# A change to a kernel

A Trainium2 kernel in raw Bass. Each change is traced through the code before it is run; then its result is given, and at the end why.

## The inputs

From the reference program:

~~~python
D_MODEL = 1024
BATCH = 1
SEQ = 256
DEPTH = 2
N_MIXERS = 2
N_POOL_LAYERS = (DEPTH + 1) // 2
N_ATTN_LAYERS = DEPTH // 2
ALPHA = (2.0 * DEPTH) ** 0.25
BETA = (8.0 * DEPTH) ** -0.25
LN_EPS = 1e-5
POOL_WINDOWS = (2, 4, 8, 16)
N_GROUPS = len(POOL_WINDOWS)
GROUP_W = D_MODEL // N_GROUPS
HEAD_DIM = 64
N_HEADS = D_MODEL // (2 * HEAD_DIM)
V_DIM = 2 * HEAD_DIM
D_ATTN = N_HEADS * V_DIM
Q_BLOCK = 128
NUM_BUCKETS = 32
MAX_EXACT = NUM_BUCKETS // 2
MAX_DISTANCE = 128
D_FF = ((int(math.ceil(8 * D_MODEL / 3)) + 255) // 256) * 256
DEPTH_2 = 1
N_HEADS_A = 8
N_HEADS_B = 8
D_A = N_HEADS_A * HEAD_DIM
D_B = N_HEADS_B * HEAD_DIM
N_IDX_HEADS = 8
IDX_DIM = 64
D_RNN = 512
N_RNN_BLOCKS = 8
RNN_BLOCK = D_RNN // N_RNN_BLOCKS
CONV_WIDTH = 4
LRU_C = 8.0
D_FF_2 = 4 * D_MODEL
MOBA_BLOCK = 256
MOBA_TOPK = 3
DSA_MAX_TOPK = 256
N_BUCKETS = 32
N_BRANCHES = 3
N_ATTN_HEADS = N_HEADS_A + N_HEADS_B
EPS = 1e-6
NEG = -1e30
D_IN = sum(IN_SPLITS)
_drawn_inputs = setup_inputs
def setup_inputs(seed=0):
    out = dict(first_inputs(seed))
    for name, value in second_inputs(seed + 1).items():
        if name != "x":
            out[name + "_2"] = value
    return out
def setup_inputs(seed=0):
    import zlib
    import numpy as np
    out = dict(_drawn_inputs(seed))
    spreads = {}
    factors = {'pool_scale': 4.373, 'subln_g': 5.042, 'b_r_2': 8.0, 'b_i_2': 6.576}
    for name, (base, spread) in spreads.items():
        noise = np.random.default_rng([zlib.crc32(name.encode()), seed]).standard_normal(out[name].shape)
        drawn = base * np.exp(spread * noise) if base else spread * noise
        out[name] = __import__('jax').numpy.asarray(drawn.astype(out[name].dtype))
    for name, factor in factors.items():
        out[name] = (out[name] * factor).astype(out[name].dtype)
    return out
~~~

## The kernel

This version passes the check below. Parts that the changes do not touch are left out, as marked.

~~~python
import math
from contextlib import ExitStack
import numpy as np
import concourse.bass as bass
from concourse import mybir
F32 = mybir.dt.float32
F32R = mybir.dt.float32r
ALU = mybir.AluOpType
ACT = mybir.ActivationFunctionType
P = 128
SEQ = 256
NT = SEQ // P
D = 1024
# ... lines 14 to 16 left out
DEPTH = 2
ALPHA = (2.0 * DEPTH) ** 0.25
LN_EPS = 1e-5
EPS = 1e-6
WINDOWS = (2, 4, 8, 16)
NG = len(WINDOWS)
REACH = max(WINDOWS)
HEADS = 8
DH = 64
# ... lines 26 to 30 left out
CT = D_RNN // P
# ... lines 32 to 35 left out
SM = DH ** -0.5
# ... lines 37 to 65 left out
U_MLP = U_WO2 + 4
U_END = U_MLP + 2 * NCH2
# ... lines 68 to 85 left out
        started += step_of(unit) is not None
        turns.append((unit, apply, score))
    assert applied == scored == started == A_END
    return turns
TURNS = mixer_turns()
# ... lines 91 to 96 stand in the diff
    COPIED[_u] = len(COPIED)
CHUNKS = [(0, 0), (0, 1), (1, 0), (1, 1), (0, 2), (1, 2)]
ROWS = {}
_row = 0
for _name, _n in (("conv_b_2", 4), ("b_r_2", 4), ("b_i_2", 4), ("lru_lambda_2", 4), ("conv_w_2", 16),
                  ("subln_g", 1)):
    ROWS[_name] = (_row, _n)
    _row += _n
NROWS = _row
# ... lines 106 to 114 left out
def pool_matrices():
    m = np.zeros((P, NG, P + REACH + P), np.float32)
    for g, w in enumerate(WINDOWS):
        full = np.zeros((SEQ, SEQ), np.float32)
        for t in range(SEQ):
            full[max(0, t + 1 - w):t + 1, t] = np.float32(1.0) / np.float32(min(t + 1, w))
        full -= np.eye(SEQ, dtype=np.float32)
# ... lines 122 to 129 left out
def build(nc, t, out):
    with ExitStack() as ctx:
        def sb(name, shape, dt=F32):
            return ctx.enter_context(nc.sbuf_tensor(name, shape, dt))
        def sem(name):
            return ctx.enter_context(nc.semaphore(name))
# ... lines 136 to 138 left out
        x = sb("x_rows", [P, NT, D])
        x_both = sb("x_both", [P, KT, 2 * SEQ], F32R)
        x_hi, x_lo = x_both[:, :, 0:SEQ], x_both[:, :, SEQ:2 * SEQ]
        table = sb("table", [P, 16, SEQ])
        gb = sb("gb", [P, 3, D])
        ident = sb("ident", [P, P])
        causal = sb("causal", [P, SEQ])
        par = sb("par", [P, NROWS])
# ... lines 147 to 150 left out
        e_lam = sb("e_lam", [P, 2])
        sub_gain = sb("sub_gain", [P, 1])
        wi_t = sb("wi_t", [KI_COLS, SEQ])[DH:KI_COLS, :]
        wi_s = sb("wi_s", [P, NT, IDX_HEADS])
        stats = sb("stats", [P, NT, 2, 6])
        mv = sb("mv", [P, NT, 2])
        vareps = sb("vareps", [P, 16])
        rstd = sb("rstd", [P, 16])
# ... lines 159 to 164 left out
        arena = sb("arena", [P, 13728])
        arena_r = sb("arena_r", [P, 6144 + 160], F32R)[:, 160:]
        def view(at, *dims):
            n = int(np.prod(dims))
            v = arena[:, at:at + n]
# ... lines 170 to 172 left out
                v = v.rearrange("p (a b c) -> p a b c", a=dims[0], b=dims[1])
            return v
        ffn_e, ffn_t, ffn_h = view(0, 512), view(512, 512), view(1024, 512)
        gate_sum, up_sum = (view(1536 + 512 * i, 2, 256) for i in range(2))
        h_hi, h_lo = ([arena_r[:, at + 1024 * j:at + 1024 * j + 512].rearrange("p (a b) -> p a b", a=2)
# ... lines 178 to 184 stand in the diff
        nbuf = view(10240, NT, D)
        v1, o1 = view(0, NT, D), view(2048, NT, D)
        qk = [view(4096 + 512 * i, 2, SEQ) for i in range(2)]
        o_hi, o_lo = (arena_r[:, 2048 * i:2048 * i + 2048].rearrange("p (h t) -> p h t", h=HEADS) for i in range(2))
        logit, prob_e, prob, prob_t = view(5120, 2, 384), view(5888, 2, 384), view(6656, 2, 384), view(7424, 2, 384)
        v_a, v_b = view(0, NT, 512), view(1024, NT, 512)
        qi, ki, dots = view(2048, 4, SEQ), view(3072, SEQ), view(3328, 2, 384)
# ... lines 192 to 194 left out
        xc, conv, yc, wri = view(9344, CT, 260), view(10384, CT, SEQ), view(11408, CT, SEQ), view(12432, 2, CT, P)
        gr, gi, ra, rt = (view(4096 + 1024 * i, CT, SEQ) for i in range(4))
        rq, gl = view(12432, CT, SEQ), view(8192, CT, SEQ)
        head_scr, sq_scr = view(10240, NT, P), view(8192, NT, D)
        merged, sig, prod = view(0, KT, SEQ), view(2048, 4, SEQ), view(3072, 4, SEQ)
        banks8 = ctx.enter_context(nc.psum_tensor("bank", [P, 8, 512], F32))
        bank = [banks8[:, i, :] for i in range(8)]
# ... lines 202 to 218 left out
        x_in = [sem(f"x_in{i}") for i in range(NT)]
        small_in = sem("small_in")
        row_in = sem("row_in")
# ... lines 222 to 228 left out
        set_done = sem("set_done")
        wri_zero = sem("wri_zero")
        pe_start = sem("pe_start")
# ... lines 232 to 234 left out
        pool_copied = sem("pool_copied")
        pool_scaled = sem("pool_scaled")
        mixed = sem("mixed")
        rows_done = sem("rows_done")
# ... lines 239 to 241 left out
        rstd_ready = sem("rstd_ready")
        ss_ready = sem("ss_ready")
# ... lines 244 to 249 left out
        psum_open = sem("psum_open")
        seeded = sem("seeded")
        scale_in = sem("scale_in")
        scale_spread = sem("scale_spread")
        scale_copied = sem("scale_copied")
# ... lines 255 to 258 left out
        small_read = sem("small_read")
# ... lines 260 to 286 left out
        yc_rounded = sem("yc_rounded")
        y_ready = sem("y_ready")
        gate_act = sem("gate_act")
        p_read = sem("p_read")
# ... lines 291 to 296 stand in the diff
            return slice(h * 512, (h + 1) * 512)
        def col(name, k=0):
            at = ROWS[name][0] + k
            return par[:, at:at + 1]
        SMALL = 16 * 4
        def cols(name, k):
            at = ROWS[name][0] + k
            return par[:, at:at + 4]
# ... lines 305 to 308 left out
        def load(eng, unit, slot, parts, waits=True):
# ... lines 310 to 319 left out
        def load_heads(eng, unit, w, q0, k0):
            dst = part(raw, unit % SLOTS, KT)
            load(eng, unit, unit % SLOTS, [(dst[:, :, h * P:(h + 1) * P], by_rows(w, 0, KT, c, P))
                                           for h, c in enumerate((q0, k0))])
        def load_ffn(eng, f, between=None):
# ... lines 325 to 345 left out
        def load_mlp(eng):
# ... lines 347 to 358 left out
            load_unit(eng, U_END - 1, by_rows(down, DFF2 // P - 2, 2, 0, D))
        @block.sync
        def _(eng):
            eng.dma_start(pool_m, t["c_pool"]).then_inc(pool_m_in, 16)
            for i in range(NT):
                eng.dma_start(x[:, i, :], t["x"][i * P:(i + 1) * P, :]).then_inc(x_in[i], 16)
# ... lines 365 to 367 left out
            def load_ln0():
                for r, name in enumerate(("ln_mix_g", "ln_mix_b")):
                    src = t[name].rearrange("a b -> (a b)")[0:D]
                    eng.dma_start(gb[:, r, :], src.partition_broadcast(P)).then_inc(ln0_in, 16)
# ... lines 372 to 398 left out
                for j in range(2):
                    load_unit(eng, U_GATE + 3 * c + j, by_rows(w, 0, KT, O_GT + b * D + of_half * 512 + j * 256, 256))
                load_unit(eng, U_GATE + 3 * c + 2,
                          by_rows(t[("w_pa_2", "w_pb_2", "w_pc_2")[b]], 0, 4, of_half * 512, 512))
# ... lines 403 to 412 stand in the diff
            return nc.tensor.matmul(*a, skip_group_check=True, **k)
        def three(out_, w, w_rest, a, a_rest, start, stop):
            mm(out_, w, a, start=start, stop=False)
            mm(out_, w, a_rest, start=False, stop=False)
            return mm(out_, w_rest, a, start=False, stop=stop)
        def project(slot, outs, hi, lo, nk=KT):
            whi, wlo = (part(w, slot, nk) for w in (w_hi, w_lo))
            for j, o in enumerate(outs):
# ... lines 421 to 424 left out
        def apart(banks, w, cols, ks, first):
            for j, b in enumerate(banks):
                for k in ks:
                    last = mm(b[:, 0:cols], w[:, k, j * P:(j + 1) * P], x_both[:, k, 0:cols],
                              start=(first and k == 0), stop=(not first and k == KT - 1))
            return last
        def project_apart(slot, banks, narrow_first=False, between=None):
            turns = [(part(w_hi, slot, KT), 2 * SEQ), (part(w_lo, slot, KT), SEQ)]
            if narrow_first:
                turns.reverse()
            for n, (w, cols) in enumerate(turns):
# ... lines 436 to 439 left out
        def first_apart(eng, unit, rounds, banks):
            whi, wlo = (part(w, unit % SLOTS, KT) for w in (w_hi, w_lo))
            eng.wait_ge(hi_done, 2 * unit + 2)
            for h in range(2):
                eng.wait_ge(x_ready, 4 * rounds + 2 * h + 2)
                apart(banks, whi, 2 * SEQ, range(4 * h, 4 * h + 4), True)
            eng.wait_ge(lo_done, unit + 1)
            return apart(banks, wlo, SEQ, range(KT), False)
        def first_project(eng, unit, rounds):
            whi, wlo = (part(w, unit % SLOTS, KT) for w in (w_hi, w_lo))
            eng.wait_ge(lo_done, unit + 1)
            for h in range(2):
                eng.wait_ge(x_ready, 4 * rounds + h + 3)
                for j, o in enumerate(two4):
# ... lines 454 to 458 left out
        def row_phase(eng, unit, rounds, begin):
            for j in range(begin, 2):
# ... lines 461 to 463 left out
                rows((unit + j) % SLOTS, acc, x_hi, x_lo, 2 * j, 2, D, False, False).then_inc(unit_done, 1)
# ... lines 465 to 483 left out
        def last_pair(eng, unit, first, second, ready=None, between=None):
# ... lines 485 to 502 left out
        def quarter_done(eng, phase, units, i, h):
            if (i, h) == (NT - 1, 1):
                eng.wait_ge(unit_done, units)
            else:
                eng.wait_ge(rows_done, 3 * phase + 2 * i + h + 1)
        acc = [[bank[0][:, :], bank[1][:, :]], [bank[2][:, :], bank[3][:, :]]]
# ... lines 509 to 541 left out
        def pe_ffn(eng, f, rounds):
# ... lines 543 to 554 left out
            def down(i, unit, slot):
                eng.wait_ge(lo_done, unit + 1)
                eng.wait_ge(h_ready, i + (f * NCH + 1))
                rows(slot, acc, h_hi[0], h_lo[0], 0, 2, D, False, False).then_inc(unit_done, 1)
# ... lines 559 to 563 left out
            eng.wait_ge(seeded, 8 + 8 * f)
# ... lines 565 to 575 left out
        def pe_mlp(eng):
# ... lines 577 to 586 left out
            def down(i, unit, slot):
                eng.wait_ge(lo_done, unit + 1)
                eng.wait_ge(m_ready, i + 1)
                rows(slot, acc, h_hi[0], h_lo[0], 0, 2, D, False, False).then_inc(unit_done, 1)
# ... lines 591 to 605 left out
            eng.wait_ge(lo_done, U_END - 1)
# ... lines 607 to 664 left out
        def pe_mixer(eng):
            score_unit = {step_of(u): u for u in range(U_QI, U_GATE)}
            for unit, apply, score_step in TURNS:
# ... lines 668 to 690 left out
                if U_VA <= unit < U_MOBA:
                    if unit == U_VA:
                        eng.wait_ge(proj_copied, COPIED[U_KI] + 1)
                        for i in range(NT):
                            last = nc.tensor.transpose(bank[5][:, IDX_HEADS * i:IDX_HEADS * (i + 1)],
                                                       wi_t[:, i * P:(i + 1) * P], ident[DH:KI_COLS, DH:KI_COLS])
# ... lines 697 to 703 left out
        def pe_gates(eng):
# ... lines 705 to 707 left out
            for m in range(2):
                for c in range(CT):
                    last = mm(bank[2 * m + c // 2][:, (c % 2) * 256:(c % 2) * 256 + 256], wri[:, m, c, :],
# ... lines 711 to 728 left out
                    eng.wait_ge(y_ready, 1)
                b = CHUNKS[c][1]
                project(unit % SLOTS, [bank[6 + j // 2][:, (j % 2) * 256:(j % 2) * 256 + 256] for j in range(4)],
                        y_hi[:, b], y_lo[:, b], nk=4).then_inc(unit_done, 1)
# ... lines 733 to 750 stand in the diff
                for k in range(KT):
                    b, o, g = bank[4 + k // 2], (k % 2) * 256, k // 2
                    last = mm(b[:, o + dst:o + dst + src.stop - src.start], x[:, i, k * P:(k + 1) * P],
# ... lines 754 to 770 stand in the diff
                        eng.wait_ge(pool_copied, g + 1)
                        if g % 2 == 0:
                            eng.wait_ge(pool_scaled, g // 2 + 1)
                    if g % 2 == 0:
                        eng.wait_ge(seeded, 2 * i + g // 2 + 1)
                    for k in range(2):
                        last = mm(acc[i][g // 2][:, (g % 2) * 256:(g % 2) * 256 + 256],
# ... lines 778 to 781 left out
            eng.wait_ge(small_read, 3)
# ... lines 783 to 788 left out
            rows(U_V % SLOTS, acc, x_hi, x_lo, 0, 2, D, True, False, (0,),
                 lambda: pe_norm(eng, V_NORM, x, ((1, 0), (1, 1))))
            eng.wait_ge(x_ready, 4 * V_NORM + 2)
            rows(U_V % SLOTS, acc, x_hi, x_lo, 0, 2, D, True, False, (1,)).then_inc(unit_done, 1)
            for j in range(1, 4):
# ... lines 794 to 796 left out
                rows((U_V + j) % SLOTS, acc, x_hi, x_lo, 2 * j, 2, D, False, j == 3).then_inc(unit_done, 1)
            def open_tile(i):
                eng.wait_ge(logits_read, HEADS - 1 + i)
                for h in range(2):
                    last = mm(acc[i][h], o_hi[:, 0, 0:P], arena_r[:, 0:512], start=True, stop=True)
                last.then_inc(psum_open, 1)
# ... lines 803 to 820 left out
            def wo_rows(j, i, between=None):
                return rows((U_WO + j) % SLOTS, acc, o_hi, o_lo, 2 * j, 2, D, False, False, (i,), between, 0)
            eng.wait_ge(lo_done, U_WO + 1)
            eng.wait_ge(seeded, 10)
# ... lines 825 to 831 left out
            eng.wait_ge(seeded, 12)
# ... lines 833 to 844 left out
            eng.wait_ge(seeded, 20)
# ... lines 846 to 852 left out
        def round_unit(eng, unit, slot, landed, fresh=False, indexer=False):
# ... lines 854 to 861 left out
            for h in range(2):
                c = slice(h * UW // 2, (h + 1) * UW // 2)
                nc.scalar.activation(w_hi[slot][:, c], raw[slot][:, c], ACT.Copy).then_inc(hi_done, 1)
        def rest_unit(eng, unit, slot, indexer=False):
# ... lines 866 to 882 left out
        def s_pair(eng, p):
            eng.wait_ge(n_turned, 4 * O_NORM + p + 1)
            nc.scalar.activation(o_hi[:, 2 * p:2 * p + 2, :], bank[7][:, :].rearrange("p (h t) -> p h t", h=2),
                                 ACT.Identity, scale=sub_gain[:, 0:1]).then_inc(x_rounded, 1)
        def s_seed_tile(eng, i, factor):
            for h in range(2):
                nc.scalar.activation(acc[i][h], x[:, i, half(h)], ACT.Copy, scale=factor).then_inc(seeded, 1)
        def s_round(eng, ev, i, h):
            count, b = quarter(ev, i, h)
            eng.wait_ge(n_turned, count)
            nc.scalar.activation(x_hi[:, 4 * h:4 * h + 4, i * P:(i + 1) * P],
                                 b[:, :].rearrange("p (k t) -> p k t", k=4), ACT.Copy).then_inc(x_rounded, 1)
        def s_rounds(eng, ev, tiles=range(NT)):
# ... lines 896 to 898 left out
        def s_seed(eng, n, factor):
            for i in range(NT):
                for h in range(2):
                    eng.wait_ge(n_ready, n + 2 * i + h + 1)
                    nc.scalar.activation(acc[i][h], x[:, i, half(h)], ACT.Copy, scale=factor).then_inc(seeded, 1)
        hidden_rows = ffn_h.rearrange("p (a b) -> p a b", a=2)
        def s_ffn(eng, f):
            u0 = U_FFN[f]
            def tanh_of(i):
                eng.wait_ge(gate_read, i + (f * NCH + 1))
                nc.scalar.activation(ffn_e.rearrange("p (a b) -> p a b", a=2), gate_sum, ACT.Tanh,
                                     scale=0.5).then_inc(tanh_done, 1)
            def round_h(i, before, buf=0):
# ... lines 912 to 914 left out
                nc.scalar.activation(h_hi[buf], hidden_rows, ACT.Copy).then_inc(h_rounded, 1)
# ... lines 916 to 934 left out
        def s_mlp(eng):
            def round_h(i, before, buf=0):
# ... lines 937 to 939 left out
                nc.scalar.activation(h_hi[buf], hidden_rows, ACT.Copy).then_inc(m_rounded, 1)
# ... lines 941 to 982 left out
        def s_copy_unit(eng, unit):
            eng.wait_ge(unit_done, unit + 1)
            both = bank[5 if unit in BANK5 else 4][:, :].rearrange("p (a b) -> p a b", a=2)
            if unit == U_KI:
                nc.scalar.activation(wi_t, bank[4][DH:KI_COLS, 0:SEQ], ACT.Copy)
                nc.scalar.activation(ki[0:DH, :], bank[4][0:DH, 0:SEQ], ACT.Copy)
                nc.scalar.activation(ki[DH:P, :], bank[4][0:DH, 0:SEQ], ACT.Copy).then_inc(proj_copied, 1)
# ... lines 990 to 998 left out
            nc.scalar.activation(dst, both, ACT.Copy).then_inc(proj_copied, 1)
# ... lines 1000 to 1033 left out
        def s_merged(eng, h):
            eng.wait_ge(merged_ready, h + 1)
            nc.scalar.activation(x_hi[:, 4 * h:4 * h + 4, :], merged[:, 4 * h:4 * h + 4, :],
                                 ACT.Identity, scale=0.5).then_inc(merged_rounded, 1)
        def s_gates(eng):
            for c in range(6):
                for j in range(3):
                    s_split(eng, U_GATE + 3 * c + j + 2)
                    if (c, j) == (0, 0):
                        eng.wait_ge(ri_ready, 1)
                        for m, o, f, k in ((0, gr, ACT.Exp, -1.0), (1, gi, ACT.Tanh, 0.5)):
                            for n in range(CT):
                                src = bank[2 * m + n // 2][:, (n % 2) * 256:(n % 2) * 256 + 256]
                                last = nc.scalar.activation(o[:, n, :], src, f, scale=k,
# ... lines 1048 to 1050 left out
                        for i in range(NT):
                            for h in range(2):
                                nc.scalar.activation(acc[i][h], x[:, i, half(h)], ACT.Copy).then_inc(seeded, 1)
                        eng.wait_ge(proj_copied, len(COPIED))
                        nc.scalar.activation(gl, yc, ACT.Square).then_inc(gelu_sq, 1)
                    if (c, j) == (1, 2):
                        eng.wait_ge(ri_sig, CT)
                        for n in range(CT):
                            nc.scalar.activation(rt[:, n, :], gr[:, n, :], ACT.Tanh, scale=lru_c[:, n:n + 1])
                            nc.scalar.activation(ra[:, n, :], gr[:, n, :], ACT.Exp, scale=lru_c[:, n:n + 1])
                            last = nc.scalar.activation(rq[:, n, :], gr[:, n, :], ACT.Exp,
                                                        scale=lru_c[:, CT + n:CT + n + 1])
                        last.then_inc(lru_act, 1)
                        eng.wait_ge(gelu_z, 1)
                        nc.scalar.activation(gl, gl, ACT.Tanh, scale=GELU_B).then_inc(gelu_t, 1)
                    if (c, j) == (2, 2):
                        eng.wait_ge(lru_u2, 1)
                        nc.scalar.activation(rt, rt, ACT.Sqrt, scale=-0.25).then_inc(lru_root, 1)
                    if (c, j) == (4, 0):
                        eng.wait_ge(yc_ready, 1)
                        nc.scalar.activation(y_hi[:, 2], yc, ACT.Copy).then_inc(yc_rounded, 1)
# ... lines 1072 to 1074 left out
                    if j < 2:
# ... lines 1076 to 1078 left out
                        nc.scalar.activation(sig[:, 2 * j:2 * j + 2, :],
                                             bank[4 + j][:, :].rearrange("p (a b) -> p a b", a=2),
                                             ACT.Tanh, scale=0.5).then_inc(gate_act, 1)
            s_merged(eng, 1)
        def s_rms(eng, n, tiles=range(NT)):
            for i in tiles:
                for h in range(2):
                    if n == 0:
                        eng.wait_ge(z_ready, 2 * i + h + 1)
                        src = x[:, i, half(h)]
                    else:
                        quarter_done(eng, 2 + n, U_MLP if n == 1 else U_END, i, h)
                        src = acc[i][h]
                    nc.scalar.activation(sq_scr[:, i, half(h)], src, ACT.Square,
# ... lines 1093 to 1123 stand in the diff
            s_ffn(eng, 0)
            eng.wait_ge(unit_done, U_V - 2)
            s_round(eng, V_NORM, 0, 0)
            s_split(eng, U_V + 1)
            s_round(eng, V_NORM, 0, 1)
            s_rounds(eng, V_NORM, (1,))
            eng.wait_ge(v_start, 1)
            nc.scalar.activation(sp[:, 2, :], sp[:, 1, :], ACT.Exp, scale=-1.0).then_inc(s_link, 1)
# ... lines 1132 to 1137 left out
            for i in range(NT):
                for h in range(2):
                    last = nc.scalar.activation(v1[:, i, h * 512:(h + 1) * 512], acc[i][h], ACT.Copy)
# ... lines 1141 to 1151 left out
            eng.wait_ge(psum_open, 2)
            s_seed_tile(eng, 0, ALPHA)
            s_softmax(eng, HEADS - 1)
            eng.wait_ge(psum_open, 3)
            s_seed_tile(eng, 1, ALPHA)
# ... lines 1157 to 1167 left out
            def scaled(i):
                eng.wait_ge(rstd_ready, 13 + i)
                for h in range(2):
                    eng.wait_ge(zg_ready, 2 * i + h + 1)
                    nc.scalar.activation(nbuf[:, i, half(h)], nbuf[:, i, half(h)], ACT.Identity,
                                         scale=rstd[:, i:i + 1]).then_inc(n_ready, 1)
# ... lines 1174 to 1183 left out
                s_split(eng, U_WO2 + j + 2)
            s_rms(eng, 1, (0,))
            s_split(eng, U_MLP + 1)
            s_rms(eng, 1, (1,))
            eng.wait_ge(unit_done, U_MLP)
# ... lines 1189 to 1194 stand in the diff
            def __call__(self, ins):
                self.n += 1
                ins.then_inc(self.s, 1)
                self.eng.wait_ge(self.s, self.n)
        V = nc.vector
        TILE_COLS = (slice(0, P), slice(P, 384))
        TABLE_COLS = (slice(P, SEQ), slice(0, SEQ))
        BACKWARDS = (slice(P - 1, None, -1), slice(SEQ - 1, None, -1))
        var_count = [0]
        def variance(out_cols, src, factor, eps):
            V.tensor_scalar(vareps[:, out_cols], src, factor, eps, ALU.mult, ALU.add).then_inc(var_ready, 1)
# ... lines 1206 to 1213 left out
        def v_pair_low(eng, p):
            eng.wait_ge(x_rounded, 4 * O_NORM + p + 1)
            h = slice(2 * p, 2 * p + 2)
            V.scalar_tensor_tensor(o_lo[:, h, :], bank[7][:, :].rearrange("p (h t) -> p h t", h=2), sub_gain[:, 0:1],
                                   o_hi[:, h, :].bitcast(F32), ALU.mult, ALU.subtract).then_inc(x_ready, 1)
        def v_statistics(eng, link, i, done):
            for h in range(2):
                done(i, h)
                ins = V.bn_stats(stats[:, i, h, :], acc[i][h])
# ... lines 1223 to 1225 left out
        def v_rows(eng, link, i, n, ready):
            for h in range(2):
                last = V.scalar_tensor_tensor(x[:, i, half(h)], acc[i][h], mv[:, i, 0:1], gb[:, 0, half(h)],
                                              ALU.subtract, ALU.mult)
            link(last)
            eng.wait_ge(rstd_ready, n)
            for h in range(2):
                V.scalar_tensor_tensor(x[:, i, half(h)], x[:, i, half(h)], rstd[:, i:i + 1], gb[:, 1, half(h)],
                                       ALU.mult, ALU.add).then_inc(ready, 1)
# ... lines 1235 to 1250 left out
        def v_merged_low(eng, h):
            eng.wait_ge(merged_rounded, h + 1)
            k = slice(4 * h, 4 * h + 4)
            V.scalar_tensor_tensor(x_lo[:, k, :], merged[:, k, :], 0.5, x_hi[:, k, :].bitcast(F32),
                                   ALU.mult, ALU.subtract).then_inc(x_ready, 2)
        def rms_variance(eng, link, n_rms, i):
            eng.wait_ge(ss_ready, 4 * n_rms + 2 * i + 2)
            link(V.tensor_tensor(sumsq[:, i, 2:3], sumsq[:, i, 0:1], sumsq[:, i, 1:2], ALU.add))
            return variance(slice(i, i + 1), sumsq[:, i, 2:3], 1.0 / D, EPS)
        def v_rms_rows(eng, i, n, row, in_psum):
            eng.wait_ge(rstd_ready, n)
            for h in range(2):
                src = acc[i][h] if in_psum else x[:, i, half(h)]
                V.scalar_tensor_tensor(nbuf[:, i, half(h)], src, rstd[:, i:i + 1], gb[:, row, half(h)],
                                       ALU.mult, ALU.mult).then_inc(n_ready, 1)
# ... lines 1266 to 1268 left out
        def v_ffn(eng, f):
# ... lines 1270 to 1273 left out
            def silu(i):
                eng.wait_ge(tanh_done, i + (f * NCH + 1))
                V.scalar_tensor_tensor(ffn_t, ffn_e, 1.0, gate_sum.rearrange("p a b -> p (a b)"), ALU.add,
                                       ALU.mult).then_inc(silu_done, 1)
# ... lines 1278 to 1318 left out
        def v_mlp(eng):
            def square(i, unit, fresh=False, final=False, b=4):
# ... lines 1321 to 1330 left out
                V.scalar_tensor_tensor(ffn_h, total, 0.0, other, ALU.max, ALU.mult).then_inc(sq_done, 1)
# ... lines 1332 to 1357 left out
        def v_logits(eng, link, a):
# ... lines 1359 to 1365 left out
            for m in range(2):
                slot = a if a < A_MOBA else 8 + 2 * (a - A_MOBA) + m if a < A_DSA else 2 * (a - A_DSA) + m
                for i in range(NT):
                    c = TILE_COLS[i]
                    src = logit[:, m, c] if a >= A_DSA else bank[2 * (a % 2) + m][:, c]
                    last = V.tensor_tensor_reduce(logit[:, m, c], src, table[:, slot, BACKWARDS[i]], -SM, 3e38,
                                                  ALU.add, ALU.min, nmax[:, m, i:i + 1])
            last.then_inc(logits_read, 1)
        def v_probs(eng, link, a):
# ... lines 1375 to 1378 left out
            if a < A_MOBA:
                link(V.tensor_scalar(rz[:, 1, :], rz[:, 1, :], neg_lam[:, 0:1], None, ALU.mult))
            for m in range(1 if a < A_MOBA else 2):
                for i, c in enumerate(TILE_COLS):
                    last = V.tensor_scalar(prob[:, m, c], prob_e[:, m, c], rz[:, m, i:i + 1], None, ALU.mult)
            if a < A_MOBA:
                link(last)
                for i, c in enumerate(TILE_COLS):
                    last = V.scalar_tensor_tensor(prob[:, 0, c], prob_e[:, 1, c], rz[:, 1, i:i + 1], prob[:, 0, c],
                                                  ALU.mult, ALU.add)
            last.then_inc(prob_ready, 1)
        def v_out_step(eng, a):
            if a < A_MOBA:
                eng.wait_ge(applied, a + 1)
                V.tensor_copy(o1[:, :, a * VD:(a + 1) * VD],
                              bank[5][:, 0:SEQ].rearrange("p (a b) -> p a b", a=2)).then_inc(o_copied, 1)
            else:
                b, pr = (a - A_MOBA) // 4, (a - A_MOBA) % 4
                eng.wait_ge(o_squared, a + 1)
                V.tensor_tensor(y_lo[:, b, pr, :], bank[5][:, 0:SEQ], y_hi[:, b, pr, :].bitcast(F32),
                                ALU.subtract).then_inc(o_copied, 1)
        def v_dots(eng, link, g):
            for m in range(2):
                eng.wait_ge(dots_relu, 2 * g + m + 1)
                for i, c in enumerate(TILE_COLS):
                    w = wi_s[:, i, 2 * g + m:2 * g + m + 1]
                    if g == 0 and m == 0:
                        last = V.tensor_scalar(score[:, c], dots[:, m, c], w, None, ALU.mult)
                    else:
                        last = V.scalar_tensor_tensor(score[:, c], dots[:, m, c], w, score[:, c], ALU.mult, ALU.add)
                last.then_inc(dots_used, 1)
                eng.wait_ge(dots_used, 2 * g + m + 1)
            if g == 3:
                eng.wait_ge(causal_in, 16)
                for i, c in enumerate(TILE_COLS):
                    last = V.scalar_tensor_tensor(work[:, c], score[:, c], IDX_SCALE, causal[:, TABLE_COLS[i]],
                                                  ALU.mult, ALU.add)
                link(last)
        def v_topk_round(eng, link):
            for i, c in enumerate(TILE_COLS):
                last = V.max(top8[:, i, :], work[:, c])
            link(last)
            for i, c in enumerate(TILE_COLS):
                last = V.match_replace(work[:, c], top8[:, i, :], work[:, c], TAKEN)
# ... lines 1423 to 1429 stand in the diff
                ins = V.scalar_tensor_tensor(o, xc[:, n, tap:tap + 256], col("conv_w_2", 4 * tap + n), o,
                                             ALU.mult, ALU.add)
                if tap:
                    link(ins)
            ins.then_inc(conv_ready, 1)
        def v_mixer(eng, link):
            for unit, apply, score_step in TURNS:
# ... lines 1437 to 1447 left out
                if unit == U_MOBA - 2 + TOPK // 8:
                    link(V.tensor_scalar(chosen, work, -2e38, NEG, ALU.is_gt, ALU.mult))
# ... lines 1450 to 1453 left out
        def v_gates(eng, link):
            for c in range(6):
                half, b = CHUNKS[c]
                for j in range(3):
# ... lines 1458 to 1463 left out
                    if (c, j) == (1, 1):
                        eng.wait_ge(gelu_sq, 1)
                        link(V.tensor_scalar(gl, gl, GELU_A, 1.0, ALU.mult, ALU.add))
                        V.tensor_tensor(gl, gl, yc, ALU.mult).then_inc(gelu_z, 1)
                    if (c, j) == (1, 2):
                        eng.wait_ge(ri_act, 2)
                        link(V.scalar_tensor_tensor(gi, gi, 1.0, conv, ALU.add, ALU.mult))
                    if (c, j) == (2, 0):
                        eng.wait_ge(lru_act, 1)
                        link(V.scalar_tensor_tensor(rt, rq, 1.0, rt, ALU.add, ALU.mult))
                        V.tensor_scalar(rt, rt, -4.0 * ROOT_MIN, None, ALU.min).then_inc(lru_u2, 1)
                    if (c, j) == (2, 1):
                        eng.wait_ge(gelu_t, 1)
                        link(V.scalar_tensor_tensor(yc, gl, 1.0, yc, ALU.add, ALU.mult))
                    if (c, j) == (3, 0):
                        eng.wait_ge(lru_root, 1)
                        link(V.tensor_tensor(rt, rt, gi, ALU.mult))
                        for n in range(CT):
                            last = V.tensor_tensor_scan(gr[:, n, :], ra[:, n, :], rt[:, n, :], 0.0, ALU.mult, ALU.add)
                        link(last)
                    if (c, j) == (3, 1):
                        V.scalar_tensor_tensor(yc, yc, 0.5, gr, ALU.mult, ALU.mult).then_inc(yc_ready, 1)
# ... lines 1486 to 1508 left out
        def _(eng):
            link = Link(eng, v_link)
            for h in range(2):
                eng.wait_ge(scale_spread, h + 1)
                V.tensor_copy(gb[:, 2, half(h)], bank[h][:, :]).then_inc(scale_copied, 1)
            eng.wait_ge(scale_copied, 2)
            for h in range(2):
                eng.wait_ge(pool_w_in[h], 16)
                w = pool_w[:, 2 * h:2 * h + 2]
                scale = gb[:, 2, half(h)].rearrange("p (g d) -> p g d", g=2).unsqueeze(2).broadcast_to([P, 2, 2, 256])
                V.tensor_tensor(w, w, scale, ALU.mult).then_inc(pool_scaled, 1)
            v_layernorm(eng, link, 0, lambda i, h: eng.wait_ge(mixed, 2 * i + h + 1), ln0_in, 32, 1)
            v_ffn(eng, 0)
            eng.wait_ge(small_read, 1)
# ... lines 1523 to 1528 left out
            V.tensor_scalar(sub_gain[:, :], col("subln_g"), 1.0 - LAMBDA_INIT, None, ALU.mult).then_inc(v_start, 1)
# ... lines 1530 to 1533 left out
            eng.wait_ge(small_read, 3)
# ... lines 1535 to 1546 left out
            def v_pair_variance(p):
                eng.wait_ge(o_squared, 2 * p + 2)
                g = slice(2 * p, 2 * p + 2)
                V.tensor_scalar(by_head[0][:, :, g], sumsq[:, :, g], 1.0 / VD, LN_EPS,
                                ALU.mult, ALU.add).then_inc(var_ready, 1)
                var_count[0] += 1
                return var_count[0]
            def v_pair_rows(p, n):
                eng.wait_ge(rstd_ready, n)
# ... lines 1556 to 1558 left out
                V.tensor_tensor(o, o, r, ALU.mult).then_inc(n_ready, 1)
# ... lines 1560 to 1591 left out
            v_layernorm(eng, link, 3, lambda i, h: quarter_done(eng, 1, U_FFN[1], i, h), gb_in, 16 * 5,
                        U_FFN[1] + 1)
            v_ffn(eng, 1)
            ffn_done = lambda i, h: quarter_done(eng, 2, U_QI, i, h)
            def with_gain(i, h):
                V.tensor_tensor(nbuf[:, i, half(h)], x[:, i, half(h)], gb[:, 2, half(h)], ALU.mult)\
# ... lines 1598 to 1626 left out
            v_low(eng, 5, 0, 0)
            v_rms_rows(eng, 1, n_rms, 1, True)
            v_low(eng, 5, 1, 0)
            v_low(eng, 5, 0, 1)
            v_low(eng, 5, 1, 1)
# ... lines 1632 to 1640 stand in the diff
            G = nc.gpsimd
            def load_gb(*names_layers):
                for name, k, r in names_layers:
                    src = t[name].rearrange("a b -> (a b)")[k * D:(k + 1) * D]
                    eng.dma_start(gb[:, r, :], src.partition_broadcast(P)).then_inc(gb_in, 16)
            done = [0, 0]
            def ln_root():
                at = slice(done[1], done[1] + 1)
                eng.wait_ge(var_ready, done[0] + 1)
                G.tensor_tensor(rstd[:, at], vareps[:, at], minus_half[:, :], ALU.pow).then_inc(rstd_ready, 1)
                done[0] += 1
            def ln_roots():
                for i in range(NT):
# ... lines 1654 to 1669 stand in the diff
            eng.wait_ge(pool_scaled, 2)
            load_gb(("ln_ffn_g", 0, 0), ("ln_ffn_b", 0, 1), ("norm_mix_g_2", 0, 2))
            eng.wait_ge(small_read, 2)
            eng.dma_start(vec_dram, vec).then_inc(vec_out, 16)
            eng.wait_ge(vec_out, 16)
            def toeplitz(slot, head, n=2):
                src = bass.AP(vec_dram.tensor, vec_dram.offset + head * 384, [[1, P], [384, n], [1, SEQ]])
# ... lines 1677 to 1680 left out
            eng.wait_ge(pe_start, 3)
            G.memset(wri, 0.0).then_inc(wri_zero, 1)
            eng.wait_ge(wri_zero, 1)
            for m, name in enumerate(("w_r_2", "w_i_2")):
# ... lines 1685 to 1690 left out
            for p in range(4):
                v, r = (a[:, 0:2 * HEADS].rearrange("p (i h) -> p i h", i=NT)[:, :, 2 * p:2 * p + 2]
                        for a in (vareps, rstd))
                eng.wait_ge(var_ready, done[0] + 1)
                G.tensor_tensor(r, v, minus_half[:, 0:1].unsqueeze(2).broadcast_to([P, NT, 2]), ALU.pow)\
                    .then_inc(rstd_ready, 1)
# ... lines 1697 to 1709 left out
            G.memset(xc[:, :, 0:3], 0.0).then_inc(set_done, 1)
            ln_roots()
            ln_roots()
def kernel(**inputs):
# ... lines 1714 to 1716 left out
    arrays = {k: np.ascontiguousarray(v) for k, v in inputs.items()}
    arrays.update(constants())
    t = {k: nc.dram_tensor(k, v.shape, mybir.dt.from_np(v.dtype), kind="ExternalInput").ap()
         for k, v in arrays.items()}
# ... lines 1721 to 1737 left out
~~~

## The check

Each version is built for the chip and then run in the instruction-level simulator with its race detector on. The run must end, and the outputs must be finite and agree with the reference within bounds. A version can fail by a data race, a semaphore race, a deadlock, NaN or inf, wrong values, a read of memory that it has not written, or a refusal by the build. The simulator fills memory that was never written with NaN and refuses most reads of bytes that still belong to an earlier tile.

## Change 1, to the kernel above

~~~diff
--- before.py
+++ after.py
@@ -91,6 +91,7 @@
 HEAD_TURNS = [(U_HEAD + i if i < 8 else None, i - 2 if i >= 2 else None, i - 1 if 1 <= i <= 8 else None)
               for i in range(10)]
 V_NORM, O_NORM = 1, 2
+LAST_ROOT = 2 + 2 + 4 + 2 + 4 + 2 + 2
 KI_COLS = DH + IDX_HEADS
 COPIED = {}
 for _u in (*range(U_HEAD, U_HEAD + 8), *range(U_QI, U_KI + 1), *range(U_MOBA, U_GATE)):
@@ -178,7 +179,7 @@
                        for j in range(2)] for at in (0, 512))
         pool_m, pool_w, pool_d = view(0, NG, 2 * P + REACH), view(2048, NG, 2, 256), view(4096, KT, SEQ)
         onehot, vec, tab = arena[0:33, 12288:12672], arena[0:24, 13056:13440], arena[0:33, 13440:13464]
-        warm, scale_row = arena[:, 8192:8320], arena[0:1, 6144:7168]
+        warm, scale_rows = arena[:, 8192:8320], arena[:, 6144:7168]
         opener = arena_r[:, 0:512]
         lp, lprod, ones = arena[0:64, 13464:13468], arena[0:64, 13468:13470], arena[0:64, 13472:13600]
         prow = arena[0:NROWS, 13600:13728]
@@ -291,6 +292,8 @@
         merged_ready = sem("merged_ready")
         merged_rounded = sem("merged_rounded")
         out_ready = sem("out_ready")
+        out_gained = sem("out_gained")
+        out_scaled = sem("out_scaled")
         stored = sem("stored")
         block = ctx.enter_context(nc.Block())
         def half(h):
@@ -403,10 +406,9 @@
             for j in range(4):
                 load_unit(eng, U_WO2 + j, by_rows(t["w_o_2"], 2 * j, 2, 0, D))
             load_mlp(eng)
-            for i in range(NT):
-                for h in range(2):
-                    eng.wait_ge(out_ready, 2 * i + h + 1)
-                    eng.dma_start(out[i * P:(i + 1) * P, half(h)], x[:, i, half(h)]).then_inc(stored, 16)
+            for n, (i, h) in enumerate(((0, 0), (0, 1), (1, 1))):
+                eng.wait_ge(out_ready, n + 1)
+                eng.dma_start(out[i * P:(i + 1) * P, half(h)], x[:, i, half(h)]).then_inc(stored, 16)
             eng.wait_ge(stored, 2 * 16 * NT)
             eng.wait_ge(vec_out, 16)
         def mm(*a, **k):
@@ -733,18 +735,13 @@
         @block.tensor
         def _(eng):
             eng.wait_ge(set_done, 1)
-            for _ in range(16):
+            for _ in range(12):
                 mm(bank[6][:, 0:P], warm, warm, start=True, stop=True)
-            eng.wait_ge(set_done, 3)
-            for n in (2, 3):
-                last = mm(bank[n][:, :], opener[:, 0:P], opener, start=True, stop=True)
-            last.then_inc(psum_open, 1)
             eng.wait_ge(scale_in, 16)
             for h in range(2):
-                mm(bank[h][:, :], ones[0:1, :], scale_row[:, half(h)], start=True, stop=True)\
+                mm(bank[h][:, :], warm, scale_rows[:, half(h)], start=True, stop=True)\
                     .then_inc(scale_spread, 1)
-            for _ in range(2):
-                mm(bank[6][:, 0:P], warm, warm, start=True, stop=True)
+            mm(bank[6][:, 0:P], warm, warm, start=True, stop=True)
             eng.wait_ge(pool_m_in, 16)
             for i, (src, dst) in enumerate(((slice(0, P + REACH), 0), (slice(P + REACH, 2 * P + REACH), P))):
                 eng.wait_ge(x_in[i], 16)
@@ -754,17 +751,18 @@
                               pool_m[:, g, src], start=(i == 0 and k % 2 == 0), stop=(i == 1))
                     if i and k % 2:
                         last.then_inc(pooled, 1)
+            eng.wait_ge(set_done, 4)
+            for n in (2, 3):
+                last = mm(bank[n][:, :], opener[:, 0:P], opener, start=True, stop=True)
+            last.then_inc(psum_open, 1)
             eng.wait_ge(pool_copied, 1)
-            for _ in range(2):
-                mm(bank[4][:, 0:P], warm, warm, start=True, stop=True)
-            eng.wait_ge(pool_copied, NG)
             eng.wait_ge(small_in, SMALL)
             eng.wait_ge(row_in, 16 * len(ROWS))
-            nc.tensor.transpose(bank[7][:, 0:NROWS], prow, ident[0:NROWS, 0:NROWS]).then_inc(pe_start, 1)
-            eng.wait_ge(set_done, 5)
-            mm(bank[7][0:24, 64:448], tab, onehot, start=True, stop=True).then_inc(pe_start, 1)
+            nc.tensor.transpose(bank[4][:, 0:NROWS], prow, ident[0:NROWS, 0:NROWS]).then_inc(pe_start, 1)
+            eng.wait_ge(set_done, 6)
+            mm(bank[4][0:24, 64:448], tab, onehot, start=True, stop=True).then_inc(pe_start, 1)
             eng.wait_ge(lam_prod, 1)
-            mm(bank[7][:, 448:450], ones, lprod, start=True, stop=True).then_inc(pe_start, 1)
+            mm(bank[4][:, 448:450], ones, lprod, start=True, stop=True).then_inc(pe_start, 1)
             for i in range(NT):
                 for g in range(NG):
                     if i == 0:
@@ -1093,31 +1091,36 @@
                                          accum_out=sumsq[:, i, h:h + 1]).then_inc(ss_ready, 1)
         @block.scalar
         def _(eng):
-            eng.dma_start(scale_row, t["pool_scale"]).then_inc(scale_in, 16)
             eng.dma_start(ident[:, :], t["c_ident"]).then_inc(small_in, 16)
             with nc.allow_non_contiguous_dma("256 numbers"):
                 eng.dma_start(lp, t["lam_p"].rearrange("a b -> b a")).then_inc(lam_in, 16)
+            eng.wait_ge(set_done, 2)
+            eng.dma_start(scale_rows[0:1, :], t["pool_scale"]).then_inc(scale_in, 16)
             for dst, src in ((onehot, t["c_onehot"]), (tab[0:32, 0:8], t["rel_table"]),
                              (tab[0:32, 8:24], t["rel_bias_2"])):
                 eng.dma_start(dst, src).then_inc(small_in, 16)
-            eng.wait_ge(set_done, 4)
+            for name, (row, n) in ROWS.items():
+                eng.dma_start(prow[row:row + n, :], t[name]).then_inc(row_in, 16)
+            eng.wait_ge(set_done, 5)
             nc.scalar.activation(nmax[:, 0, 0:1], minus_half[:, :], ACT.Copy)
-            for i in range(NT):
-                eng.wait_ge(x_in[i], 16)
-                if i == 1:
-                    eng.wait_ge(psum_open, 1)
+            eng.wait_ge(x_in[0], 16)
+            for h in range(2):
+                eng.wait_ge(scale_copied, h + 1)
+                nc.scalar.activation(acc[0][h], x[:, 0, half(h)], ACT.Copy, scale=ALPHA).then_inc(seeded, 1)
+            def seed_tile1():
+                eng.wait_ge(x_in[1], 16)
+                eng.wait_ge(psum_open, 1)
                 for h in range(2):
-                    if i == 0:
-                        eng.wait_ge(scale_copied, h + 1)
-                    nc.scalar.activation(acc[i][h], x[:, i, half(h)], ACT.Copy, scale=ALPHA).then_inc(seeded, 1)
+                    nc.scalar.activation(acc[1][h], x[:, 1, half(h)], ACT.Copy, scale=ALPHA).then_inc(seeded, 1)
             for g in range(NG):
                 eng.wait_ge(pooled, g + 1)
                 nc.scalar.activation(pool_d[:, 2 * g:2 * g + 2, :], bank[4 + g][:, :].rearrange("p (a b) -> p a b", a=2),
                                      ACT.Copy).then_inc(pool_copied, 1)
+            seed_tile1()
             eng.wait_ge(pe_start, 3)
-            nc.scalar.activation(par[:, :], bank[7][:, 0:NROWS], ACT.Copy).then_inc(small_read, 1)
-            nc.scalar.activation(vec, bank[7][0:24, 64:448], ACT.Copy, scale=1.0 / SM).then_inc(small_read, 1)
-            nc.scalar.activation(e_lam[:, :], bank[7][:, 448:450], ACT.Exp).then_inc(small_read, 1)
+            nc.scalar.activation(par[:, :], bank[4][:, 0:NROWS], ACT.Copy).then_inc(small_read, 1)
+            nc.scalar.activation(vec, bank[4][0:24, 64:448], ACT.Copy, scale=1.0 / SM).then_inc(small_read, 1)
+            nc.scalar.activation(e_lam[:, :], bank[4][:, 448:450], ACT.Exp).then_inc(small_read, 1)
             s_split(eng, 0)
             s_rounds(eng, 0)
             s_split(eng, 1)
@@ -1189,6 +1192,12 @@
             s_rounds(eng, 5)
             s_mlp(eng)
             s_rms(eng, 2)
+            eng.wait_ge(out_gained, 1)
+            eng.wait_ge(rstd_ready, LAST_ROOT)
+            nc.scalar.activation(x[:, 1, 0:512], nbuf[:, 1, 0:512], ACT.Identity,
+                                 scale=rstd[:, 1:2]).then_inc(out_scaled, 1)
+            eng.wait_ge(out_scaled, 1)
+            eng.dma_start(out[P:SEQ, half(0)], x[:, 1, 0:512]).then_inc(stored, 16)
         class Link:
             def __init__(self, eng, s):
                 self.eng, self.s, self.n = eng, s, 0
@@ -1423,7 +1432,7 @@
             link(last)
         def v_conv(eng, link, n):
             eng.wait_ge(proj_copied, COPIED[U_XC + 1] + 1)
-            eng.wait_ge(set_done, 6)
+            eng.wait_ge(set_done, 7)
             o = conv[:, n, :]
             link(V.tensor_scalar(o, xc[:, n, 3:259], col("conv_w_2", 12 + n), col("conv_b_2", n), ALU.mult, ALU.add))
             for tap in (2, 1, 0):
@@ -1632,9 +1641,13 @@
             v_split(eng, U_MLP + 1)
             v_mlp(eng)
             for i in range(NT):
+                if i == NT - 1:
+                    quarter_done(eng, 4, U_END, i, 0)
+                    V.tensor_tensor(nbuf[:, i, 0:512], acc[i][0], gb[:, 0, 0:512], ALU.mult).then_inc(out_gained, 1)
                 eng.wait_ge(rstd_ready, rms_variance(eng, link, 2, i))
-                for h in range(2):
-                    V.scalar_tensor_tensor(x[:, i, half(h)], acc[i][h], rstd[:, i:i + 1], gb[:, 0, half(h)],
+                for h in range(2 if i < NT - 1 else 1):
+                    at = h if i < NT - 1 else 1
+                    V.scalar_tensor_tensor(x[:, i, half(at)], acc[i][at], rstd[:, i:i + 1], gb[:, 0, half(at)],
                                            ALU.mult, ALU.mult).then_inc(out_ready, 1)
         @block.gpsimd
         def _(eng):
@@ -1654,16 +1667,15 @@
                     done[1] = i
                     ln_root()
             G.memset(warm, 1.0).then_inc(set_done, 1)
+            G.memset(scale_rows, 0.0).then_inc(set_done, 1)
             G.memset(ones, 1.0).then_inc(set_done, 1)
             G.memset(opener.bitcast(F32), 1.0).then_inc(set_done, 1)
             G.memset(minus_half[:, :], -0.5).then_inc(set_done, 1)
-            eng.wait_ge(set_done, 4)
+            eng.wait_ge(set_done, 5)
             G.memset(tab[32:33, :], 1.0).then_inc(set_done, 1)
-            for name, (row, n) in ROWS.items():
-                eng.dma_start(prow[row:row + n, :], t[name]).then_inc(row_in, 16)
             eng.dma_start(causal[:, :], t["c_causal"]).then_inc(causal_in, 16)
             eng.wait_ge(lam_in, 16)
-            eng.wait_ge(set_done, 5)
+            eng.wait_ge(set_done, 6)
             G.tensor_tensor(lprod, lp[:, 0:4:2], lp[:, 1:4:2], ALU.mult).then_inc(lam_prod, 1)
             ln_roots()
             eng.wait_ge(n_ready, 4)
~~~

### Trace

1. The hunks, in order.
 - `LAST_ROOT = 2+2+4+2+4+2+2` = 18, a wait value on `rstd_ready`.
 - `scale_row` (partition 0) becomes `scale_rows = arena[:, 6144:7168]`.
 - Semaphores `out_gained` and `out_scaled` are added.
 - Sync stores three quarters: (0,0), (0,1), (1,1).
 - PE: 12 warm matmuls, scale spread with K=128 from `warm`, openers into banks 2 and 3 after pooling, parameter outputs moved from bank 7 to bank 4, waits `set_done` 4 and 6.
 - Scalar: scale DMA after `set_done` 2, six `prow` loads taken over, tile 1 seeding after the pool copies, bank 4 reads.
 - Scalar tail: scales `nbuf[:,1,0:512]` into `x` and stores it.
 - `v_conv` waits `set_done` 7.
 - Vector tail: gain product of quarter (1,0) first, then only half 1 of tile 1.
 - GpSimd: one more memset, waits 5 and 6, `prow` loads gone.

2. `set_done` in GpSimd order: `warm` 1, `scale_rows` 2, `ones` 3, `opener` 4, `minus_half` 5, `tab[32:33]` 6, `xc[:, :, 0:3]` 7. PE warm waits 1, the scale DMA 2, the openers 4, the `nmax` copy from `minus_half` 5, the `tab` matmul 6, `lprod` 6, `v_conv` 7. Each matches the memset it needs, and each increment comes from one engine.

3. Arena overlap. `pool_m` is 0..1088, `pool_w` 2048..4096, `pool_d` 4096..6144, `scale_rows` 6144..7168, `warm` 8192..8320. The memset now covers 128 partitions but touches no startup neighbour. `prow` at 13600..13728 begins where `ones` (13472..13600) ends.

4. Is row 0 of `scale_rows` written twice without order? `G.memset(scale_rows, 0.0)` gives `set_done` 2, and Scalar waits for it before `dma_start(scale_rows[0:1, :], ...)`. PE waits `scale_in` 16, the full count, so it sees zeros in rows 1..127 and the scale in row 0. `warm` is 1.0 everywhere, so the product is row 0 broadcast, with no NaN term. Output is 128 partitions × 512 fp32, one bank.

5. Accumulation bits. Banks 0 and 1 are written whole with `start=True`, then read by Vector. Scalar seeds bank h after `scale_copied` h+1, so Vector may read bank 1 while Scalar writes bank 0, which are different banks. Banks 2 and 3 are written by the openers, then `psum_open` 1, then `seed_tile1`. The Trainium skill's PSUM page says engine writes leave the bits alone and a matmul without the first flag adds where they are set. All 512 columns have been written in each bank, so the seeds are accumulated upon. `seeded` goes 1, 2 for tile 0 and 3, 4 for tile 1, matching `2 * i + g // 2 + 1`.

6. Could moving the openers deadlock? PE reaches them after all `pooled` increments, needing only `set_done` 4. Scalar needs `pooled` 1..4, then `x_in[1]` and `psum_open` 1, then `pe_start` 3. PE needs `pool_copied` 1 for bank 4, then `small_in` 64, `row_in` 96, `set_done` 6, `lam_prod` 1. `small_in` has ident, onehot and two tab loads, 4×16 = 64. `row_in` has six names, 96, all issued by Scalar before its first compute wait. `lam_prod` needs `lam_in` and `set_done` 6 only. Scalar's wait on `scale_copied` is met through `scale_spread`, which PE issues before pooling. No cycle.

7. Bank 4 in place of bank 7. Scalar copies group g from bank 4+g. PE writes bank 4 after `pool_copied` 1, while Scalar may read banks 5, 6, 7 or write 2, 3. No shared bank. The removed wait `pool_copied, NG` guarded bank 7, no longer written there, and the mixing loop waits `pool_copied` g+1 itself. The columns 0:33, 64:448, 448:450 are disjoint, and nothing in them accumulates, so cleared bits do no harm. Scalar reads after `pe_start` 3. PE then mixes into banks 0..3 and waits `small_read` 3. The few lines 778 to 781 between are left out; the visible mixing matmuls stay in `acc`.

8. The `prow` loads on the Scalar queue write separate rows, and PE waits their full total. They are plain fp32 copies, which the hardware descriptor path can do. GpSimd no longer depends on them.

9. Output counts. Vector emits `out_ready` for (0,0), (0,1), then `at = 1` for tile 1: 1, 2, 3. The sync list is in that same order. `stored` receives 3×16 from Sync and 16 from Scalar, 64, equal to `2 * 16 * NT`. The wait takes the full sum, so mixing of partial counts cannot pass it early.

10. Is `LAST_ROOT` the last root? `scaled` waits `13 + i`, so 13 and 14 belong to the first RMS; the second takes 15, 16 and the last 17, 18. `rms_variance(..., 2, 1)` writes column 1 and produces root 18, and Scalar reads `rstd[:, 1:2]` after it. Root 18 needs `ss_ready` 12, which Scalar increments in `s_rms(eng, 2)` before its wait. `out_gained` needs `rows_done` 15, 3·4+2+0+1, and in Vector's order tile 0's root 17, whose squares Scalar also issues before its wait. No cycle.

11. `nbuf[:,1,0:512]` is arena 11264..11776. `sq_scr` is 8192..10240, so the squares do not touch it. Earlier `nbuf` readers precede the MLP, whose rows PE must finish before `rows_done` 15. Scalar reads it after `out_gained`. `x[:,1,0:512]` is written only by Scalar now, and its DMA waits `out_scaled` 1. The visible last RMS takes its source from `acc`, not `x`. The new `tensor_tensor` has one PSUM and one SBUF input, legal for Vector; `gb[:, 0]` was already read by tile 0.

12. Bank 2 at the tail. Scalar's Square and Vector's gain product both read `acc[1][0]`, both released by `rows_done` 15. Nothing orders the two reads. The skill's PSUM page warns that ScalarE and VectorE reads of one bank × quadrant at once do collide. As data they are two reads, with no write between, so no value depends on their order. By timing, Vector arrives after tile 0's second square, link, variance, root and two 512-column PSUM operations, well over 2 µs after `rows_done` 14. Scalar's square of bank 2 starts at `rows_done` 15, and needs about 0.6 µs. If PE's next quarter comes about 1.3 µs after the previous, Scalar is finished first, though no semaphore ensures it. Whether the detector objects to unordered reads of one bank is not shown.

13. Values: (acc·gain)·rstd against (acc·rstd)·gain differs by rounding only.

14. Weighing. Startup counts, zero rows, bank 4 and the final store total all close. The one open place is the unordered pair of reads of bank 2, a possible bank conflict rather than a byte race, and likely apart in time. The riskiest new write, Scalar into `x[:, 1, 0:512]`, is closed by `out_gained` and `LAST_ROOT` before and `out_scaled` after. The forecast is a pass, with the bank conflict as the main alternative.

Verdict before the run: it passes the check (chance of passing: 69 in 100).

### Result

The version failed with a data race.

~~~text
PsumBankConflict: PSUM bank conflict (core 0): Activation READ(bank) and the earlier DVE READ(bank) both use PSUM bank 2, partitions 0-31, and nothing orders them: the earlier instruction is DVE instruction #949 and engine Activation is only synchronized with DVE instructions through #944.
Prior Instruction I-7338 : DVE TensorTensor wait:S[rows_done]>=15 out=[dt.float32@arena_set+11264:[[13728, 128], [1, 512]]] in=[dt.float32@bank_set+1024:[[4096, 128], [1, 512]], dt.float32@gb_set:[[3072, 128], [1, 512]]] op=AluOpType.mult  update:S[out_gained]++1
Current Instruction I-5908 : ACT Activation wait:S[rows_done]>=15 out=[dt.float32@arena_set+9216:[[13728, 128], [1, 512]], dt.float32@sumsq_set+8:[[16, 128], [1, 1]]] in=[dt.float32@bank_set+1024:[[4096, 128], [1, 512]], 0, 1, 0] func=ActivationFunctionType.Square  update:S[ss_ready]++1
~~~

## Trying a fix

Step 12 found this fault: DVE #949, I-7338, is the gain product reading bank 2, and I-5908 is Scalar's Square. Both wait only `rows_done` 15; Activation knows DVE through #944. Waiting `ss_ready` 4·2+2·1+1 = 11 places Vector's read after that Square.

~~~diff
--- before.py
+++ after.py
@@ -1643,5 +1643,5 @@
             for i in range(NT):
                 if i == NT - 1:
-                    quarter_done(eng, 4, U_END, i, 0)
+                    eng.wait_ge(ss_ready, 4 * 2 + 2 * i + 1)
                     V.tensor_tensor(nbuf[:, i, 0:512], acc[i][0], gb[:, 0, 0:512], ALU.mult).then_inc(out_gained, 1)
                 eng.wait_ge(rstd_ready, rms_variance(eng, link, 2, i))
~~~

`ss_ready` 11 comes from the Square of quarter (1, 0), which itself waits `rows_done` 15, so PE's writes stay ordered before the product too. Scalar issues all four squares before it waits `out_gained`, so no cycle forms. Its last Square reads bank 3, and Vector reads bank 3 only after `ss_ready` 12. Totals and layout are unchanged. The remaining risk is a second fault in the new stores after the reported point. Chance of passing: 91 in 100.

The patched version passed the check.

The run confirms that one wait closes the bank 2 conflict and that no further fault follows in the simulated run; the patched version was not run on a chip. It cures the fault, because `ss_ready` 11 orders PE's writes, Scalar's Square and Vector's read in turn. It gives up only the chance that the gain product overlaps that Square. The product may still overlap the Square of bank 3. The printed code shows no other place to mend.

## Why change 1 failed

The rule that decides the case is that two engines' accesses to one PSUM bank in the same 32-partition quadrant need an order even when both are reads. The message applies it, and the Trainium skill's PSUM page states it for the chip: overlapping ScalarE and VectorE reads of one bank × quadrant raise an error and mostly return wrong data. Whether these two overlap in time there is not run.

In the kernel before the change every Vector read of tile 1 in the last RMS followed `rms_variance`, which waits for `ss_ready` 4·2 + 2·1 + 2 = 12, after both squares.

The trace in hindsight. Step 12 found the exact pair and then set it aside; step 14 built the pass on that. It assumed an order from timing: "Vector arrives after tile 0's second square, link, variance, root", "about 1.3 µs after the previous". Those intervals come from no printed line, and the message lists the DVE read as the earlier instruction, the opposite of the assumed order.

It also wrote "Whether the detector objects to unordered reads of one bank is not shown", which is true of the check as printed, but the page it cited includes reads against reads, so the unordered pair should have weighed towards a failure. "As data they are two reads" is wrong as comfort for PSUM, since colliding readers mostly get wrong data. Steps 10 and 11 recount correctly (18 roots, column 11264), but they covered deadlock and SBUF bytes only, not the bank.

To carry over. When a change moves a PSUM access ahead of a wait on another engine's access to the same bank and 32-partition quadrant, check that some semaphore still orders the two accesses, reads against reads included. Two waits on the same producer count do not order the consumers, and estimated times do not either.
